# A change to a kernel

A Trainium2 kernel in Tile for eight cores. Each change is traced through the code before it is run; then its result is given, and at the end why.

## The inputs

From the reference program:

~~~python
D_MODEL = 2048
BATCH = 1
SEQ = 256
DEPTH = 1
MIX_WIDTH = D_MODEL
CONV_WIDTH = MIX_WIDTH // 2
CONV_GROUPS = 8
CONV_K = 3
ATTN_WIDTH = MIX_WIDTH - CONV_WIDTH
N_DIFF_HEADS = 8
DIFF_DK = ATTN_WIDTH // N_DIFF_HEADS // 2
DIFF_DV = 2 * DIFF_DK
FFN_DIM = 5632
Q_BLOCK = 128
EPS = 1e-6
IN_COLS = 3 * CONV_WIDTH + 3 * ATTN_WIDTH
kernel_name = "hybrid_conv_diffattn_macaron_block"
_drawn_inputs = setup_float32
def setup_float32(seed: int = 0) -> dict:
    key = jax.random.key(0)
    ks = jax.random.split(key, 20)
    f32 = jnp.float32
    def w(k, shape, fan_in):
        return jax.random.normal(k, shape, f32) * fan_in ** -0.5
    def gain(k, shape):
        return 1.0 + 0.05 * jax.random.normal(k, shape, f32)
    return {
        "x": jax.random.normal(ks[0], (BATCH, SEQ, D_MODEL), f32),
        "ffn1_norm": gain(ks[1], (DEPTH, D_MODEL)),
        "ffn1_w_gate": w(ks[2], (DEPTH, D_MODEL, FFN_DIM), D_MODEL),
        "ffn1_w_up": w(ks[3], (DEPTH, D_MODEL, FFN_DIM), D_MODEL),
        "ffn1_w_down": w(ks[4], (DEPTH, FFN_DIM, D_MODEL), FFN_DIM),
        "mix_norm": gain(ks[5], (DEPTH, D_MODEL)),
        "w_in": w(ks[6], (DEPTH, D_MODEL, IN_COLS), D_MODEL),
        "conv_w": w(ks[7], (DEPTH, CONV_K, CONV_WIDTH), CONV_K),
        "lambda_q1": 0.1 * jax.random.normal(ks[8], (DEPTH, DIFF_DK), f32),
        "lambda_k1": 0.1 * jax.random.normal(ks[9], (DEPTH, DIFF_DK), f32),
        "lambda_q2": 0.1 * jax.random.normal(ks[10], (DEPTH, DIFF_DK), f32),
        "lambda_k2": 0.1 * jax.random.normal(ks[11], (DEPTH, DIFF_DK), f32),
        "subln_w": gain(ks[12], (DEPTH, DIFF_DV)),
        "w_out": w(ks[13], (DEPTH, MIX_WIDTH, D_MODEL), MIX_WIDTH),
        "ffn2_norm": gain(ks[14], (DEPTH, D_MODEL)),
        "ffn2_w_gate": w(ks[15], (DEPTH, D_MODEL, FFN_DIM), D_MODEL),
        "ffn2_w_up": w(ks[16], (DEPTH, D_MODEL, FFN_DIM), D_MODEL),
        "ffn2_w_down": w(ks[17], (DEPTH, FFN_DIM, D_MODEL), FFN_DIM),
        "final_norm": gain(ks[18], (D_MODEL,)),
    }
def setup_float32(seed=0):
    import zlib
    import numpy as np
    out = dict(_drawn_inputs(seed))
    spreads = {}
    factors = {'lambda_k1': 8.0, 'lambda_q2': 8.0, 'subln_w': 2.925, 'ffn2_norm': 3.661}
    for name, (base, spread) in spreads.items():
        noise = np.random.default_rng([zlib.crc32(name.encode()), seed]).standard_normal(out[name].shape)
        drawn = base * np.exp(spread * noise) if base else spread * noise
        out[name] = __import__('jax').numpy.asarray(drawn.astype(out[name].dtype))
    for name, factor in factors.items():
        out[name] = (out[name] * factor).astype(out[name].dtype)
    return out
def setup_inputs():
    return {k: jnp.asarray(v).astype(jnp.bfloat16) for k, v in setup_float32(0).items()}
~~~

## The kernel

This version passes the check below. Parts that the changes do not touch are left out, as marked.

~~~python
import ml_dtypes
import numpy as np
from concourse import mybir
import concourse.bass as bass
ALL = [list(range(8))]
A8 = ("core_a", "core_b", "hbm")
F32 = mybir.dt.float32
BF = mybir.dt.bfloat16
I32 = mybir.dt.int32
ACTF = mybir.ActivationFunctionType
ALU = mybir.AluOpType
AX = mybir.AxisListType
ENG = mybir.EngineType
EPS = 1e-6
D = 2048
NK = 16
FF = 704
def input_shard_spec():
    return {
        "ffn1_w_gate": (None, None, A8),
        "ffn1_w_up": (None, None, A8),
        "ffn1_w_down": (None, A8, None),
        "w_in": (None, None, "core_a"),
        "w_out": (None, None, A8),
        "ffn2_w_gate": (None, None, A8),
        "ffn2_w_up": (None, None, A8),
        "ffn2_w_down": (None, None, A8),
    }
def _const_tables():
    t = np.zeros((128, 272), np.float32)
    t[:, 0:128] = np.eye(128)
    for p in range(128):
        t[p, 128 + p % 16] = 1.0
    q = np.arange(128)[:, None]
    k = np.arange(128)[None, :]
    t[:, 144:272] = np.where(k <= q, 0.0, -1e30)
    m = np.zeros((8, 128, 2), np.float32)
    m[:4, :, 0] = 1.0
    m[4:, :, 1] = 1.0
    return t.astype(ml_dtypes.bfloat16), m
class Event:
    def __init__(self):
        self.time = None
class Emitter:
    def __init__(self):
        self.t = 0.0
        self.c = 0.0
        self.eng = {}
        self.procs = []
        self.n = 0
    def spawn(self, gen, prio, at=None):
        self.n += 1
        self.procs.append([prio, self.n, self.t if at is None else at, gen])
    def left(self, more=0.0):
        return max(0.0, self.c + more - self.t)
    def run(self):
        while self.procs:
            def wake(p):
                if isinstance(p[2], Event):
                    return None if p[2].time is None else p[2].time
                return p[2]
            known = [(wake(p), p) for p in self.procs if wake(p) is not None]
            ready = [p for w, p in known if w <= self.t + 1e-9]
            if not ready:
                self.t = min(w for w, _ in known)
                continue
            p = min(ready, key=lambda p: (p[0], p[1]))
            self.c = self.t
            try:
                v = next(p[3])
            except StopIteration:
                self.procs.remove(p)
                continue
            p[2] = v if isinstance(v, Event) else self.t + v
class Timed:
    def __init__(self, em, eng, key, fixed, per):
        self.em, self.engine, self.key, self.fixed, self.per = em, eng, key, fixed, per
        em.eng[key] = 0.0
    def __getattr__(self, name):
        f = getattr(self.engine, name)
        def call(*a, **kw):
            r = f(*a, **kw)
            o = a[0] if a else kw["out"]
            if name == "tensor_reduce":
                o = a[1]
            n = 1
            for d in list(o.shape)[1:]:
                n *= int(d)
            em = self.em
            end = max(em.c + 0.12, em.eng[self.key]) + self.fixed + n * self.per
            em.eng[self.key] = em.c = end
            return r
        return call
HOP = 2.35
def kernel(tc, ins, outs):
    nc = tc.nc
    out = outs[0]
    em = Emitter()
    V = Timed(em, nc.vector, "V", 0.065, 1 / 960)
    S = Timed(em, nc.scalar, "S", 0.1, 1 / 1220)
    G, T = nc.gpsimd, nc.tensor
# ... lines 102 to 106 left out
    def sync_after(later, earlier):
        tc.add_manual_dep(later.ins, earlier.ins.name,
                          mybir.DependencyInfo(mybir.DependencyClass.Sync, mybir.DependencyReason.DATA),
                          reason="dma pacing")
# ... lines 111 to 117 left out
    ):
        def bank(h, name):
            print("PRED", name, round(em.t, 2))
            return pp.tile([128, 512], F32, tag=f"g{h}", name=name)
        def bank_bf(h, name):
            return pp.tile([128, 1024], BF, tag=f"g{h}", name=name)
        def obank(name):
            print("PRED", name, round(em.t, 2))
            return pp.tile([128, 512], F32, tag="o", name=name, bufs=2)
        def mm(o, lhsT, rhs, n, start, stop):
            T.matmul(o, lhsT=lhsT, rhs=rhs, start=start, stop=stop, skip_group_check=True)
            em.t += max(n, 50) / 1950.0
            em.c = em.t + 0.05
        def tr(o, in_, idn):
            T.transpose(o, in_, idn)
            em.t += 128 / 1950.0
            em.c = em.t + 0.05
        def hop():
            return em.left(HOP + (0.9 if clock[0] > em.c else 0.0))
        def until(t):
            return max(0.0, t - em.t)
        warm = cp.tile([128, 512], BF, name="warm")
        nc.vector.memset(warm[:], 0.0)
        tab = cp.tile([128, 272], BF, name="tab")
        vec1 = cp.tile([16, 128], BF, name="vec1")
# ... lines 143 to 145 left out
        ident = tab[:, 0:128]
        sel1 = tab[:, 128:144]
        cmask = tab[:, 144:272]
        big = [ap.tile([128, 6144], BF, name=f"big{h}") for h in range(2)]
        x_sb = [cp.tile([128, D], BF, name=f"x{h}") for h in range(2)]
# ... lines 151 to 154 left out
        fin_t = [ap.tile([128, 8, 129], F32, name=f"fin{h}") for h in range(2)]
# ... lines 156 to 162 left out
        def wload(out_ap, in_ap, nbytes, key=None, depth=3):
            d = nc.sync.dma_start(out=out_ap, in_=in_ap)
            if len(pace) >= depth + 6:
                sync_after(d, pace[-depth])
            pace.append(d)
            clock[0] += nbytes / 330e3
            if key is not None:
                arrive[key] = clock[0] + 1.0
            return d
        def load_gu(f, first=False):
# ... lines 173 to 175 left out
            for i in range(8):
                w = wp.tile([128, 2, 2, FF], BF, tag=f"gu{i}", name=f"gu{i}_{f}")
# ... lines 178 to 186 left out
        vecs = cp.tile([128, 128], BF, name="vecs")
# ... lines 188 to 195 left out
        selown = cp.tile([128, 16], BF, name="selown")
        nc.gpsimd.dma_start(out=selown[:], in_=tab_d[:, bass.ds(pid_g * 16, 16)])
        msk = cp.tile([128, 2], F32, name="msk")
        nc.gpsimd.dma_start(out=msk[:], in_=msk_d[bass.ds(pid_g, 1), :, :].rearrange("a p c -> (a p) c"))
        lamv = cp.tile([128, 4, 64], BF, name="lamv")
        for i, n in enumerate(["lambda_q1", "lambda_k1", "lambda_q2", "lambda_k2"]):
            nc.gpsimd.dma_start(out=lamv[:, i, :], in_=ins[n][:, :].to_broadcast([128, 64]))
        gfin = cp.tile([128, 256], BF, name="gfin")
        nc.gpsimd.dma_start(out=gfin[:],
                            in_=ins["final_norm"][bass.ds(pid_g * 256, 256)].unsqueeze(0).to_broadcast([128, 256]))
        wd1_t = wp.tile([128, 6, D], BF, tag="wd", name="wd1")
# ... lines 207 to 210 left out
        win = wp.tile([128, 4, 4, 3, 256], BF, name="win")
# ... lines 212 to 216 left out
        wo = wp.tile([128, 16, 256], BF, name="wo")
# ... lines 218 to 220 left out
        late = {}
        def load_wd2():
            w = wp.tile([128, 8, 6, 256], BF, tag="wd", name="wd2")
            v = ins["ffn2_w_down"][0]
            for r in range(8):
                wload(w[:, r, 0:5, :], v[r * FF:r * FF + 640, :].rearrange("(c p) n -> p c n", p=128), 128 * 5 * 512)
            wload(w[0:64, :, 5, :], v.rearrange("(r q) n -> q r n", q=FF)[640:704, :, :], 64 * 8 * 512, ("wd2", 0))
            return w
        ones_f = cp.tile([128, 128], F32, name="ones_f")
        nc.vector.memset(ones_f[:], 1.0)
        g1T = cp.tile([128, 16], F32, name="g1T")
        epsD = cp.tile([128, 1], F32, name="epsD")
        nc.vector.memset(epsD[:], EPS)
        gT = cp.tile([128, 32], F32, name="gT")
        sel25 = cp.tile([128, 16], BF, name="sel25")
        qz = [ap.tile([128, 2, 2, 128], BF, name=f"qz{h}") for h in range(2)]
        aT1 = [ap.tile([128, 6, 128], BF, tag=f"aT{h}", name=f"aT_{h}") for h in range(2)]
# ... lines 238 to 240 left out
        kT = ap.tile([128, 2, 256], BF, name="kT")
        u = ap.tile([128, 2, 258], BF, name="u")
        G.memset(u[:], 0.0)
        v_sb = [ap.tile([128, 2, 128], BF, name=f"v{h}") for h in range(2)]
        rB = {(n, h): ap.tile([128, 128], F32, name=f"rB_{n}{h}") for n in ("x", "f1", "mx") for h in range(2)}
        rc = {(n, h): ap.tile([128, 1], F32, name=f"rc_{n}{h}") for n in ("x", "mx") for h in range(2)}
        ssr = [ap.tile([8, 128], F32, name=f"ssr{h}") for h in range(2)]
        x2 = [ap.tile([128, 2, 128], F32, name=f"x2_{h}") for h in range(2)]
        xtok = [ap.tile([128, 256], F32, name=f"xtok{h}") for h in range(2)]
        xres = [ap.tile([128, 8, 2, 16], F32, name=f"xres{h}") for h in range(2)]
        def warmup(n):
            wb = obank("warm_ps")
            for i in range(n):
                T.matmul(wb[:, 0:256], lhsT=warm[:, 0:128], rhs=warm[:, 0:256], start=True, stop=True, skip_group_check=True)
        warmup(10)
        ps = bank_bf(1, "ps_vec1")
        T.transpose(ps[:, 0:16], vec1[:], ident[0:16, 0:16])
        V.tensor_copy(g1T[:], ps[:, 0:16])
        def rsqrt(dst, src, n, p, w, nm):
            xs = sp.tile([128, 16], F32, tag="nr_x", name=f"nrx_{nm}")[0:p, 0:w]
            t = sp.tile([128, 16], F32, tag="nr_t", name=f"nrt_{nm}")[0:p, 0:w]
            V.tensor_scalar(xs, src, 1.0 / n, EPS, op0=ALU.mult, op1=ALU.add)
            V.tensor_scalar(dst.bitcast(I32), xs.bitcast(I32), -0.5, float(0x5F3759DF), op0=ALU.mult, op1=ALU.add)
            for _ in range(2):
                V.tensor_tensor(t, dst, dst, op=ALU.mult)
                V.scalar_tensor_tensor(t, t, -0.5, xs, op0=ALU.mult, op1=ALU.mult)
                V.scalar_tensor_tensor(dst, t, 1.5, dst, op0=ALU.add, op1=ALU.mult)
        gmix = cp.tile([128, NK, 16], F32, name="gmix")
        lr = cp.tile([128, 8], F32, name="lr")
        nlam = cp.tile([128, 1], F32, name="nlam")
        subl = cp.tile([128, 1], F32, name="subl")
        cdiag = cp.tile([128, 3, 2, 128], BF, name="cdiag")
        identf = cp.tile([128, 128], F32, name="identf")
        def late_consts():
            ps = pp.tile([128, 1024], BF, tag="o", name="ps_vec", bufs=2)
            T.transpose(ps[:, 0:128], vecs[:], ident)
            V.tensor_copy(gT[:], ps[:, 0:32])
            V.tensor_copy(gmix[:], gT[:, 0:16].unsqueeze(2).to_broadcast([128, NK, 16]))
            lp = sp.tile([128, 2, 64], F32, name="lp", bufs=1)
            V.tensor_tensor(lp[:, 0, :], lamv[:, 0, :], lamv[:, 1, :], op=ALU.mult)
            V.tensor_tensor(lp[:, 1, :], lamv[:, 2, :], lamv[:, 3, :], op=ALU.mult)
            V.tensor_reduce(lr[:, 0:2], lp[:], axis=AX.X, op=ALU.add)
            S.activation(lr[:, 2:4], lr[:, 0:2], ACTF.Exp)
            V.tensor_scalar(nlam[:], lr[:, 3:4], lr[:, 2:3], -0.2, op0=ALU.subtract, op1=ALU.add)
            V.tensor_scalar(subl[:], gT[:, 18:19], msk[:, 1:2], 0.8, op0=ALU.mult, op1=ALU.mult)
            for k in range(3):
                for i in range(2):
                    V.tensor_scalar(cdiag[:, k, i, :], ident, gT[:, 20 + 2 * k + i:21 + 2 * k + i], msk[:, 0:1],
                                    op0=ALU.mult, op1=ALU.mult)
            V.tensor_copy(identf[:], ident)
            V.tensor_scalar(sel25[:], sel1, 0.25, None, op0=ALU.mult)
        def spread(n, h):
            dg = sp.tile([128, 128], F32, tag="dgf", name=f"dgf_{n}{h}")
            V.tensor_scalar(dg[:], ident, rc[(n, h)][:, 0:1], None, op0=ALU.mult)
            yield em.left()
            b = obank(f"sp_{n}{h}")
            mm(b[:, 0:128], ones_f[:], dg[:], 512, True, True)
            V.tensor_copy(rB[(n, h)][:], b[:, 0:128])
        hT1 = {}
        ht_ready = {}
        def first_norm(h):
            x = x_sb[h]
            hT = sp.tile([128, NK, 128], BF, tag="part", bufs=3, name=f"hT1_{h}")
            hT1[h] = hT
            ss = sp.tile([128, 8], F32, tag="ss", name=f"ss{h}")
            for q4 in range(4):
                ps = bank_bf(h, f"psx{h}{q4}")
                for c in range(4):
                    c2 = q4 * 4 + c
                    tr(ps[:, c * 128:c * 128 + 128], x[:, c2 * 128:c2 * 128 + 128], ident)
                V.tensor_tensor(hT[:, 4 * q4:4 * q4 + 4, :], ps[:, 0:512].rearrange("p (c t) -> p c t", c=4),
                                g1T[:, 4 * q4:4 * q4 + 4].unsqueeze(2).to_broadcast([128, 4, 128]), op=ALU.mult)
                ht_ready[(h, q4)] = em.c
                if q4 % 2 == 0:
                    em.c = em.t
                    j1 = sp.tile([128, 512], F32, tag="th", name=f"j1{h}{q4}")
                    S.activation(j1[:].bitcast(BF), x[:, 512 * q4:512 * q4 + 1024], ACTF.Square, accum_out=ss[:, q4:q4 + 1])
                yield 0
            def stats():
                V.tensor_tensor(ss[:, 4:5], ss[:, 0:1], ss[:, 2:3], op=ALU.add)
                rsqrt(rc[("x", h)][:], ss[:, 4:5], D, 128, 1, f"x{h}")
                yield from spread("x", h)
            em.spawn(stats(), 0, at=em.t + 3.0)
        def swiglu_evac(g, u_, r, dst, p, w, nm):
            rb = r[0:p, :] if w == 128 else r[0:p, :].unsqueeze(1).to_broadcast([p, w // 128, 128])
            def v3(a):
                return a if w == 128 else a.rearrange("p (c t) -> p c t", t=128)
            tm = sp.tile([128, 512], F32, tag="tm", name=f"tm_{nm}")[0:p, 0:w]
            th = sp.tile([128, 512], F32, tag="th", name=f"th_{nm}")[0:p, 0:w]
            V.tensor_tensor(v3(tm), v3(g), rb, op=ALU.mult)
            S.activation(th, tm, ACTF.Tanh, scale=0.5)
            V.scalar_tensor_tensor(tm, th, 1.0, tm, op0=ALU.add, op1=ALU.mult)
            V.tensor_tensor(dst, v3(tm), v3(u_), op=ALU.mult)
        def gate_up1(h):
            w, aT, f = gu1, aT1[h], "ffn1"
            while (h, 3) not in ht_ready:
                yield 0.05
            t = hT1[h]
            r_ = rB[("x", h)]
            b0, b1, b2 = bank(h, f"g_f1{h}"), bank(h, f"u_f1{h}"), bank(h, f"t_f1{h}")
            b3 = obank(f"v_f1{h}")
            for k in range(NK):
                ta = max(arrive[(f, "gu", k // 2)], ht_ready[(h, k // 4)] + 0.1)
                if ta > em.t:
                    yield ta - em.t
                wk, r = w[k // 2][:, k % 2, :, :], t[:, k, :]
                for m in range(10):
                    if m < 8:
                        gu_, i = m // 4, m % 4
                        o, l = (b0, b1)[gu_][:, i * 128:i * 128 + 128], wk[:, gu_, i * 128:i * 128 + 128]
                    else:
                        i = m - 8
                        o, l = b2[:, i * 128:i * 128 + 128], wk[:, i, 512:640]
                    mm(o, l, r, 128, k == 0 and m in (0, 4, 8), k == NK - 1)
                    if m in (3, 7, 9):
                        yield 0
            c0 = em.c
            swiglu_evac(b0[:], b1[:], r_, aT[:, 0:4, :], 128, 512, f"a_f1{h}")
            em.c = c0
            swiglu_evac(b2[:, 0:128], b2[:, 128:256], r_, aT[:, 4, :], 128, 128, f"b_f1{h}")
            for k in range(NK):
                wk, r = w[k // 2][:, k % 2, :, :], t[:, k, :]
                for i in range(2):
                    mm(b3[64 * i:64 * i + 64, 0:128], wk[:, i, 640:704], r, 64, k == 0, k == NK - 1)
            swiglu_evac(b3[0:64, 0:128], b3[64:128, 0:128], r_, aT[0:64, 5, :], 64, 128, f"c_f1{h}")
            late[("a_ready", h)] = em.c
            yield 0
        def gate_up2(h, send):
            w, aT, f = late["gu"], aT1[h], "ffn2"
            t = hag2[h]
            r_ = rB[("mx", h)]
            for g in range(2):
                b = bank(h, f"gu{g}_f2{h}")
                for k in range(NK):
                    ta = arrive[(f, "gu", k // 2)]
                    if ta > em.t:
                        yield ta - em.t
                    wk, r = w[k // 2][:, k % 2, :, :], t[:, k // 2, (k % 2) * 128:(k % 2) * 128 + 128]
                    for gu_ in range(2):
                        for i in range(2):
                            c = 2 * g + i
                            mm(b[:, gu_ * 256 + i * 128:gu_ * 256 + i * 128 + 128], wk[:, gu_, c * 128:c * 128 + 128], r,
                               128, k == 0 and gu_ == 0 and i == 0, k == NK - 1)
                    yield 0
                swiglu_evac(b[:, 0:256], b[:, 256:512], r_, aT[:, 2 * g:2 * g + 2, :], 128, 256, f"g{g}_f2{h}")
            send(0)
            b = bank(h, f"gu2_f2{h}")
            for k in range(NK):
                wk, r = w[k // 2][:, k % 2, :, :], t[:, k // 2, (k % 2) * 128:(k % 2) * 128 + 128]
                for i in range(2):
                    mm(b[:, i * 128:i * 128 + 128], wk[:, i, 512:640], r, 128, k == 0 and i == 0, k == NK - 1)
                if k % 2:
                    yield 0
            swiglu_evac(b[:, 0:128], b[:, 128:256], r_, aT[:, 4, :], 128, 128, f"b_f2{h}")
            b3 = bank(h, f"gu3_f2{h}")
            for k in range(NK):
                wk, r = w[k // 2][:, k % 2, :, :], t[:, k // 2, (k % 2) * 128:(k % 2) * 128 + 128]
                for i in range(2):
                    mm(b3[64 * i:64 * i + 64, 0:128], wk[:, i, 640:704], r, 64, k == 0, k == NK - 1)
            swiglu_evac(b3[0:64, 0:128], b3[64:128, 0:128], r_, aT[0:64, 5, :], 64, 128, f"c_f2{h}")
            send(1)
            yield 0
        def down1(h, part):
            aT = aT1[h]
            r_ = rc[("x", h)][:, 0:1]
            def one(b, n, k):
                p = 64 if k == 5 else 128
                mm(b[:], aT[0:p, k, :], wd1_t[0:p, k, n * 512:n * 512 + 512], 512, k == 0, k == 5)
            def evac(b, n):
                sl = slice(n * 512, n * 512 + 512)
                if n == 3:
                    S.activation(part[:, 1536:1792], b[:, 0:256], ACTF.Copy, scale=r_)
                    V.tensor_scalar(part[:, 1792:2048], b[:, 256:512], r_, None, op0=ALU.mult)
                elif n == 1:
                    V.tensor_scalar(part[:, sl], b[:], r_, None, op0=ALU.mult)
                else:
                    S.activation(part[:, sl], b[:], ACTF.Copy, scale=r_)
            if h == 0:
                yield until(late[("a_ready", h)])
                bs = [bank(h, f"o{n}_f1{h}") for n in range(2)] + [obank(f"o{n}_f1{h}") for n in range(2, 4)]
                for k in range(4):
                    ta = arrive[("wd1", k)]
                    if ta > em.t:
                        yield ta - em.t
                    for n in range(4):
                        one(bs[n], n, k)
                        yield 0
                ta = arrive[("wd1", 5)]
                if ta > em.t:
                    yield ta - em.t
                for n in range(4):
                    one(bs[n], n, 4)
                    one(bs[n], n, 5)
                    evac(bs[n], n)
                    late[("p_ready", h)] = em.c
                    yield 0
            else:
                yield until(late[("a_ready", h)])
                for n in range(4):
                    b = obank(f"o{n}_f1{h}")
                    for k in range(6):
                        one(b, n, k)
                        if k % 2 == 1 and k < 5:
                            yield 0
                    evac(b, n)
                    late[("p_ready", h)] = em.c
                    yield 0
        with tc.collective(
            replica_groups=ALL,
            shared_outs=[t[:] for t in big + fin_t + ssr + xres] + [rB[("f1", h)][:] for h in range(2)],
            sems=20,
        ) as cc:
            sems = list(cc.sems)
            def xchg(dst, src, **kw):
                s1 = sems.pop()
                inc = cc.remote_dma_broadcast_einops(dst, src, remote_sem=s1, **kw)
                cc.wait_inc(s1, inc, acquire=[dst])
            def f1_exchange(h):
                nm = f"f1{h}"
                part = late[("part", h)]
                r = rcv[h]
                xchg(r, part[:], rearrange="R (S t) f -> S (R t) f")
                b = bank(h, f"red_{nm}")
                xs = x_sb[h]
                for c in range(NK):
                    mm(b[:, c * 16:c * 16 + 16], xs[:, c * 128:c * 128 + 128], selown[:], 16, c == 0, False)
                em.c = late[("p_ready", h)]
                yield hop()
                for c in range(NK):
                    mm(b[:, c * 16:c * 16 + 16], r[:, c * 128:c * 128 + 128], sel25[:], 16, False, c == NK - 1)
                hh = sp.tile([128, 256], BF, tag="hh", name=f"hh_{nm}")
                V.tensor_tensor(hh[:], b[:, 0:256], gmix[:].rearrange("p c t -> p (c t)"), op=ALU.mult)
                xchg(hag1[h], hh[:], repeat="R p f -> S p R f")
                c0 = em.c
                y = sp.tile([128, 256], F32, tag="y1", name=f"y_{nm}")
                V.tensor_copy(y[:], b[:, 0:256])
                sq = sp.tile([128, 256], F32, tag="sq", name=f"sq_{nm}")
                S.activation(sq[:], b[:, 0:256], ACTF.Square)
                rd = sp.tile([128, 16], F32, tag="rd", name=f"rd_{nm}")
                V.tensor_reduce(rd[:], sq[:].rearrange("p (c t) -> p t c", t=16), axis=AX.X, op=ALU.add)
                def stats():
                    yield 0
                    b2 = obank(f"st_{nm}")
                    mm(b2[:, 0:16], ones_f[:], rd[:], 100, True, True)
                    se = sp.tile([128, 16], F32, tag="se", name=f"se_{nm}")
                    rsqrt(se[:], b2[:, 0:16], D, 128, 16, nm)
                    xchg(rB[("f1", h)][:].rearrange("p (r t) -> p r t", r=8), se[:], repeat="R p f -> S p R f")
                    xchg(xres[h][:].rearrange("p r i t -> p r (i t)"), y[:].rearrange("p (s f) -> p s f", s=8),
                         rearrange="R p S f -> S p R f")
                em.spawn(stats(), 0, at=em.c)
                em.c = c0
                yield hop()
            def attn_head(h, i, fin, ob, vr):
# ... lines 494 to 496 left out
                for c2 in range(2):
                    o = sb[:, c2 * 256:c2 * 256 + nk]
                    mm(o, q[:, i, c2, :], kT[:, i, 0:nk], nk, c2 == 0, False)
                    mm(sb[:, c2 * 256 + nk - 128:c2 * 256 + nk], ident, cmask, 128, False, c2 == 1)
                mx = sp.tile([128, 8], F32, tag=f"mx{i}", name=f"mx{h}{i}")
                pr_ = sp.tile([128, 2, 256], BF, tag=f"pr{i}", name=f"pr{h}{i}", bufs=1)
                dg = sp.tile([128, 2, 128], BF, tag=f"dg{i}", name=f"dg{h}{i}", bufs=1)
                V.tensor_reduce(mx[:, 0:2], sb[:].rearrange("p (c k) -> p c k", c=2)[:, :, 0:nk], axis=AX.X, op=ALU.max,
                                negate=True)
                for c2 in range(2):
# ... lines 507 to 517 left out
                aTb = sp.tile([128, 2, 128], BF, tag=f"aTb{i}", name=f"aTb{h}{i}", bufs=1)
# ... lines 519 to 528 left out
            def mixer(h):
# ... lines 530 to 533 left out
                P0 = sp.tile([128, 2, 128], F32, tag="P0", name=f"P0_{h}")
                vT = sp.tile([128, 2, 128], BF, tag="vT", name=f"vT_{h}")
                ob = []
                tk = slice(h * 128, h * 128 + 128)
                vr = Event()
                fins = [Event(), Event()]
                def tile_mm(j, i, o, st):
                    ta = arrive[("win", j)]
                    if ta > em.t:
                        yield ta - em.t
                    for k in range(NK):
                        mm(o, win[:, k // 4, k % 4, j, i * 128:i * 128 + 128], t[:, :, k * 16:k * 16 + 16], 128,
                           st and k == 0, k == NK - 1)
                        if k % 4 == 3:
                            yield 0
                for i in range(2):
                    for j in range(2):
                        yield from tile_mm(j, i, pb[i][:, j * 128:j * 128 + 128], j == 0)
                    src = pb[i][:, 0:128]
                    for c2 in range(2):
                        pr = slice(64 * c2, 64 * c2 + 64)
                        V.scalar_tensor_tensor(q[pr, i, c2, :], src[pr, :], 0.125, r_[pr, :], op0=ALU.mult, op1=ALU.mult)
                    V.tensor_tensor(kT[:, i, tk], pb[i][:, 128:256], r_[:], op=ALU.mult)
                    em.spawn(attn_head(h, i, fins[i], ob, vr), 1 + h, at=em.c)
                    V.tensor_tensor(P0[:, i, :], src, r_[:], op=ALU.mult)
                for i in range(2):
                    yield from tile_mm(2, i, pb[2][:, i * 128:i * 128 + 128], i == 0)
                V.tensor_tensor(vT[:], pb[2][:, 0:256].rearrange("p (i t) -> p i t", i=2),
                                r_[:].unsqueeze(1).to_broadcast([128, 2, 128]), op=ALU.mult)
                yield em.left()
                pv = bank_bf(h, f"pv{h}")
                for i in range(2):
                    tr(pv[:, i * 128:i * 128 + 128], vT[:, i, :], ident)
                S.copy(v_sb[h][:], pv[:, 0:256].rearrange("p (i t) -> p i t", i=2))
                V.tensor_tensor(u[:, :, 2 + h * 128:130 + h * 128], kT[:, :, tk], vT[:], op=ALU.mult)
                vr.time = em.c
                yield em.left()
                bc = bank(h, f"cv{h}")
                for i in range(2):
                    for k in range(3):
                        mm(bc[:, i * 128:i * 128 + 128], cdiag[:, k, i, :],
                           u[:, i, h * 128 + k:h * 128 + k + 128], 128, i == 0 and k == 0, k == 2)
                yc = sp.tile([128, 256], F32, tag="yc", name=f"yc_{h}")
                V.tensor_tensor(yc[:], P0[:].rearrange("p i t -> p (i t)"), bc[:, 0:256], op=ALU.mult)
                for i in range(2):
                    yield fins[i]
                os_ = sp.tile([128, 256], BF, tag="os", name=f"os{h}")
                jq = sp.tile([128, 256], F32, tag="sq", name=f"jq{h}")
                st = sp.tile([128, 8], F32, tag="st", name=f"st{h}")
                ob = ob[0]
                for i in range(2):
                    S.activation(jq[:, i * 128:i * 128 + 128], ob[:, i * 128:i * 128 + 128], ACTF.Square,
                                 accum_out=st[:, i:i + 1])
                c0 = em.c
                S.copy(os_[:], ob[:, 0:256])
                em.c = c0
                rsqrt(st[:, 4:6], st[:, 0:2], 128, 128, 2, f"at{h}")
                dr = sp.tile([128, 2, 128], BF, tag="dr", name=f"dr{h}")
                for i in range(2):
                    V.tensor_scalar(dr[:, i, :], ident, st[:, 4 + i:5 + i], None, op0=ALU.mult)
                yield em.left()
                bt = bank(h, f"bt{h}")
                for i in range(2):
                    mm(bt[:, i * 128:i * 128 + 128], os_[:, i * 128:i * 128 + 128], dr[:, i, :], 128, i == 0, True)
                yT = sp.tile([128, 256], BF, tag="yT", name=f"yT{h}")
                V.scalar_tensor_tensor(yT[:], bt[:, 0:256], subl[:, 0:1], yc[:], op0=ALU.mult, op1=ALU.add)
                xchg(yag[h], yT[:], repeat="R p f -> S p R f")
                yield hop()
                bx = bank(h, f"wo{h}")
                for k in range(NK):
                    for i in range(2):
                        mm(bx[:, i * 128:i * 128 + 128], wo[:, k, i * 128:i * 128 + 128],
                           yag[h][:, k // 2, (k % 2) * 128:(k % 2) * 128 + 128], 128, k == 0 and i == 0, k == NK - 1)
                    if k % 4 == 3:
                        yield 0
# ... lines 609 to 611 left out
                hh = sp.tile([128, 256], BF, tag="hh", name=f"hh_mx{h}")
                V.tensor_scalar(hh[:, 0:128], x2[h][:, 0, :], gT[:, 16:17], None, op0=ALU.mult)
                S.activation(hh[:, 128:256], x2[h][:, 1, :], ACTF.Copy, scale=gT[:, 17:18])
                c0 = em.c
                xchg(hag2[h], hh[:], repeat="R p f -> S p R f")
                sq = sp.tile([128, 256], F32, tag="sq", name=f"sq_mx{h}")
                S.activation(sq[:], x2[h][:].rearrange("p i t -> p (i t)"), ACTF.Square)
                def stats():
                    b = obank(f"ssp{h}")
                    for i in range(2):
                        mm(b[0:1, 0:128], ones_f[:, 0:1], sq[:, i * 128:i * 128 + 128], 512, i == 0, i == 1)
                    row = sp.tile([1, 128], F32, tag="row", name=f"row{h}")
                    V.tensor_copy(row[:], b[0:1, 0:128])
                    xchg(ssr[h][:], row[:], repeat="R t f -> S (R t) f")
                    yield hop()
                    b = obank(f"ssc{h}")
                    mm(b[:, 0:1], ssr[h][:], ones_f[0:8, 0:1], 64, True, True)
                    rsqrt(rc[("mx", h)][:], b[:, 0:1], D, 128, 1, f"mx{h}")
                    yield from spread("mx", h)
                    yield 1.0
                    b = obank(f"xt{h}")
                    for i in range(2):
                        T.transpose(b[:, i * 128:i * 128 + 128], x2[h][:, i, :], identf[:])
                    S.copy(xtok[h][:], b[:, 0:256])
                    V.tensor_scalar(rc[("mx", h)][:], rc[("mx", h)][:], 0.25, None, op0=ALU.mult)
                em.spawn(stats(), 0, at=em.c)
                em.c = c0
                yield hop()
            gu1_done = [Event(), Event()]
            dn1_done = [Event(), Event()]
            gu2_done = [Event(), Event()]
            def half(h):
                em.spawn(first_norm(h), 1 + h, at=3.4 + 4.5 * h)
                yield 3.6 + 4.5 * h
                yield from gate_up1(h)
                gu1_done[h].time = em.t
                if h == 1:
                    clock[0] = max(clock[0], em.t)
                    late["gu"] = load_gu("ffn2")
                part = sp.tile([128, D], BF, tag="part", bufs=3, name=f"part_f1{h}")
                late[("part", h)] = part
                yield from down1(h, part)
                if h == 1:
                    clock[0] = max(clock[0], em.t)
                    late["wd"] = load_wd2()
                yield from f1_exchange(h)
                yield from mixer(h)
                def send(piece):
                    c = slice(0, 4) if piece == 0 else slice(4, 6)
                    dst = aag[h][:, :, 0:512] if piece == 0 else aag[h][:, :, 512:768]
                    xchg(dst, aT1[h][:, c, :].rearrange("p c t -> p (c t)"), repeat="R p f -> S p R f")
                yield from gate_up2(h, send)
                gu2_done[h].time = em.t
                if h == 0:
                    yield gu2_done[1]
                yield max(0.0, arrive[("wd2", 0)] - em.t)
                if h == 1:
                    nc.scalar.preload_act_table(ACTF.Sqrt)
                w = late["wd"]
                bd = obank(f"dn{h}")
                for c in range(6):
                    p = 64 if c == 5 else 128
                    for r in range(8):
                        mm(bd[:, 0:256], aag[h][0:p, r, c * 128:c * 128 + 128], w[0:p, r, c, :], 256,
                           c == 0 and r == 0, c == 5 and r == 7)
                        if r % 4 == 3:
                            yield 0
                x3 = sp.tile([128, 256], F32, tag="y1", name=f"x3_{h}")
                V.scalar_tensor_tensor(x3[:], bd[:, 0:256], rc[("mx", h)][:, 0:1], xtok[h][:], op0=ALU.mult, op1=ALU.add)
                msg = sp.tile([128, 129], F32, tag="msg", name=f"msg{h}")
                jq = sp.tile([128, 256], F32, tag="sq", name=f"jf{h}")
                S.activation(jq[:], x3[:], ACTF.Square, accum_out=msg[:, 128:129])
                V.tensor_tensor(msg[:, 0:128].bitcast(BF), x3[:], gfin[:], op=ALU.mult)
                f = fin_t[h]
                xchg(f[:], msg[:], repeat="R p f -> S p R f")
                yield hop()
                rf = sp.tile([128, 4], F32, tag="rf", name=f"rf{h}")
                V.tensor_reduce(rf[:, 0:1], f[:, :, 128:129].rearrange("p r f -> p (r f)"), axis=AX.X, op=ALU.add)
                S.activation(rf[:, 1:2], rf[:, 0:1], ACTF.Sqrt, scale=1.0 / D, bias=epsD[:, 0:1])
                V.reciprocal(rf[:, 2:3], rf[:, 1:2])
                fo = sp.tile([128, 8, 256], BF, tag="part", bufs=3, name=f"fo{h}")
# ... lines 693 to 699 left out
            def consts():
                yield 14.0
                late_consts()
# ... lines 703 to 707 left out
~~~

## The check

Each version is built for the chip and then run in the instruction-level simulator with its race detector on. The run must end, and the outputs must be finite and agree with the reference within bounds. A version can fail by a data race, a semaphore race, a deadlock, NaN or inf, wrong values, a read of memory that it has not written, or a refusal by the build. The simulator fills memory that was never written with NaN and refuses most reads of bytes that still belong to an earlier tile. Tile gives a tile its slot at its first write; tiles of one tag take their slots in the order in which the code first writes them, while other ready work may be reordered; a deadlock over slots is found when the kernel is built.

## Change 1, to the kernel above

~~~diff
--- before.py
+++ after.py
@@ -51,6 +51,8 @@
     def spawn(self, gen, prio, at=None):
         self.n += 1
         self.procs.append([prio, self.n, self.t if at is None else at, gen])
+    def prio(self, v):
+        self.cur[0] = v
     def left(self, more=0.0):
         return max(0.0, self.c + more - self.t)
     def run(self):
@@ -66,6 +68,7 @@
                 continue
             p = min(ready, key=lambda p: (p[0], p[1]))
             self.c = self.t
+            self.cur = p
             try:
                 v = next(p[3])
             except StopIteration:
@@ -252,19 +255,25 @@
             wb = obank("warm_ps")
             for i in range(n):
                 T.matmul(wb[:, 0:256], lhsT=warm[:, 0:128], rhs=warm[:, 0:256], start=True, stop=True, skip_group_check=True)
-        warmup(10)
-        ps = bank_bf(1, "ps_vec1")
-        T.transpose(ps[:, 0:16], vec1[:], ident[0:16, 0:16])
-        V.tensor_copy(g1T[:], ps[:, 0:16])
+        warmup(12)
+        def load_g1():
+            ps = bank_bf(1, "ps_vec1")
+            T.transpose(ps[:, 0:16], vec1[:], ident[0:16, 0:16])
+            V.tensor_copy(g1T[:], ps[:, 0:16])
         def rsqrt(dst, src, n, p, w, nm):
             xs = sp.tile([128, 16], F32, tag="nr_x", name=f"nrx_{nm}")[0:p, 0:w]
             t = sp.tile([128, 16], F32, tag="nr_t", name=f"nrt_{nm}")[0:p, 0:w]
             V.tensor_scalar(xs, src, 1.0 / n, EPS, op0=ALU.mult, op1=ALU.add)
+            yield em.left()
             V.tensor_scalar(dst.bitcast(I32), xs.bitcast(I32), -0.5, float(0x5F3759DF), op0=ALU.mult, op1=ALU.add)
+            yield em.left()
             for _ in range(2):
                 V.tensor_tensor(t, dst, dst, op=ALU.mult)
+                yield em.left()
                 V.scalar_tensor_tensor(t, t, -0.5, xs, op0=ALU.mult, op1=ALU.mult)
+                yield em.left()
                 V.scalar_tensor_tensor(dst, t, 1.5, dst, op0=ALU.add, op1=ALU.mult)
+                yield em.left()
         gmix = cp.tile([128, NK, 16], F32, name="gmix")
         lr = cp.tile([128, 8], F32, name="lr")
         nlam = cp.tile([128, 1], F32, name="nlam")
@@ -289,6 +298,7 @@
                                     op0=ALU.mult, op1=ALU.mult)
             V.tensor_copy(identf[:], ident)
             V.tensor_scalar(sel25[:], sel1, 0.25, None, op0=ALU.mult)
+        rbev = {(n, h): Event() for n in ("x", "f1", "mx", "tok") for h in range(2)}
         def spread(n, h):
             dg = sp.tile([128, 128], F32, tag="dgf", name=f"dgf_{n}{h}")
             V.tensor_scalar(dg[:], ident, rc[(n, h)][:, 0:1], None, op0=ALU.mult)
@@ -296,6 +306,7 @@
             b = obank(f"sp_{n}{h}")
             mm(b[:, 0:128], ones_f[:], dg[:], 512, True, True)
             V.tensor_copy(rB[(n, h)][:], b[:, 0:128])
+            rbev[(n, h)].time = em.c
         hT1 = {}
         ht_ready = {}
         def first_norm(h):
@@ -308,35 +319,44 @@
                 for c in range(4):
                     c2 = q4 * 4 + c
                     tr(ps[:, c * 128:c * 128 + 128], x[:, c2 * 128:c2 * 128 + 128], ident)
+                if h == 0 and q4 == 0:
+                    load_g1()
                 V.tensor_tensor(hT[:, 4 * q4:4 * q4 + 4, :], ps[:, 0:512].rearrange("p (c t) -> p c t", c=4),
                                 g1T[:, 4 * q4:4 * q4 + 4].unsqueeze(2).to_broadcast([128, 4, 128]), op=ALU.mult)
                 ht_ready[(h, q4)] = em.c
-                if q4 % 2 == 0:
-                    em.c = em.t
-                    j1 = sp.tile([128, 512], F32, tag="th", name=f"j1{h}{q4}")
-                    S.activation(j1[:].bitcast(BF), x[:, 512 * q4:512 * q4 + 1024], ACTF.Square, accum_out=ss[:, q4:q4 + 1])
+                em.c = em.t
+                j1 = sp.tile([128, 256], F32, tag="sq", name=f"j1{h}{q4}")
+                S.activation(j1[:].bitcast(BF), x[:, 512 * q4:512 * q4 + 512], ACTF.Square, accum_out=ss[:, q4:q4 + 1])
                 yield 0
             def stats():
-                V.tensor_tensor(ss[:, 4:5], ss[:, 0:1], ss[:, 2:3], op=ALU.add)
-                rsqrt(rc[("x", h)][:], ss[:, 4:5], D, 128, 1, f"x{h}")
+                V.tensor_reduce(ss[:, 4:5], ss[:, 0:4], axis=AX.X, op=ALU.add)
+                yield from rsqrt(rc[("x", h)][:], ss[:, 4:5], D, 128, 1, f"x{h}")
                 yield from spread("x", h)
             em.spawn(stats(), 0, at=em.t + 3.0)
-        def swiglu_evac(g, u_, r, dst, p, w, nm):
+        def swiglu_evac(*a):
+            ev = Event()
+            em.spawn(swiglu_gen(ev, *a), 0, at=em.c)
+            return ev
+        def swiglu_gen(ev, g, u_, r, dst, p, w, nm):
+            yield rbev[r]
+            r = rB[r]
             rb = r[0:p, :] if w == 128 else r[0:p, :].unsqueeze(1).to_broadcast([p, w // 128, 128])
             def v3(a):
                 return a if w == 128 else a.rearrange("p (c t) -> p c t", t=128)
-            tm = sp.tile([128, 512], F32, tag="tm", name=f"tm_{nm}")[0:p, 0:w]
-            th = sp.tile([128, 512], F32, tag="th", name=f"th_{nm}")[0:p, 0:w]
+            tm = sp.tile([128, w], F32, tag=f"tm{w}", name=f"tm_{nm}", bufs=3)[0:p, :]
+            th = sp.tile([128, w], F32, tag=f"th{w}", name=f"th_{nm}", bufs=3)[0:p, :]
             V.tensor_tensor(v3(tm), v3(g), rb, op=ALU.mult)
             S.activation(th, tm, ACTF.Tanh, scale=0.5)
+            yield em.left()
             V.scalar_tensor_tensor(tm, th, 1.0, tm, op0=ALU.add, op1=ALU.mult)
             V.tensor_tensor(dst, v3(tm), v3(u_), op=ALU.mult)
+            ev.time = em.c
         def gate_up1(h):
             w, aT, f = gu1, aT1[h], "ffn1"
             while (h, 3) not in ht_ready:
                 yield 0.05
             t = hT1[h]
-            r_ = rB[("x", h)]
+            r_ = ("x", h)
             b0, b1, b2 = bank(h, f"g_f1{h}"), bank(h, f"u_f1{h}"), bank(h, f"t_f1{h}")
             b3 = obank(f"v_f1{h}")
             for k in range(NK):
@@ -354,21 +374,24 @@
                     mm(o, l, r, 128, k == 0 and m in (0, 4, 8), k == NK - 1)
                     if m in (3, 7, 9):
                         yield 0
-            c0 = em.c
-            swiglu_evac(b0[:], b1[:], r_, aT[:, 0:4, :], 128, 512, f"a_f1{h}")
-            em.c = c0
-            swiglu_evac(b2[:, 0:128], b2[:, 128:256], r_, aT[:, 4, :], 128, 128, f"b_f1{h}")
+            evs = [swiglu_evac(b0[:, 256 * g:256 * g + 256], b1[:, 256 * g:256 * g + 256], r_, aT[:, 2 * g:2 * g + 2, :],
+                               128, 256, f"a{g}_f1{h}") for g in range(2)]
+            evs.append(swiglu_evac(b2[:, 0:128], b2[:, 128:256], r_, aT[:, 4, :], 128, 128, f"b_f1{h}"))
             for k in range(NK):
                 wk, r = w[k // 2][:, k % 2, :, :], t[:, k, :]
                 for i in range(2):
                     mm(b3[64 * i:64 * i + 64, 0:128], wk[:, i, 640:704], r, 64, k == 0, k == NK - 1)
-            swiglu_evac(b3[0:64, 0:128], b3[64:128, 0:128], r_, aT[0:64, 5, :], 64, 128, f"c_f1{h}")
-            late[("a_ready", h)] = em.c
-            yield 0
+            evs.append(swiglu_evac(b3[0:64, 0:128], b3[64:128, 0:128], r_, aT[0:64, 5, :], 64, 128, f"c_f1{h}"))
+            for e in evs:
+                yield e
+        def after(evs, f, *a):
+            for e in evs if isinstance(evs, tuple) else (evs,):
+                yield e
+            f(*a)
         def gate_up2(h, send):
             w, aT, f = late["gu"], aT1[h], "ffn2"
             t = hag2[h]
-            r_ = rB[("mx", h)]
+            r_ = ("mx", h)
             for g in range(2):
                 b = bank(h, f"gu{g}_f2{h}")
                 for k in range(NK):
@@ -382,8 +405,8 @@
                             mm(b[:, gu_ * 256 + i * 128:gu_ * 256 + i * 128 + 128], wk[:, gu_, c * 128:c * 128 + 128], r,
                                128, k == 0 and gu_ == 0 and i == 0, k == NK - 1)
                     yield 0
-                swiglu_evac(b[:, 0:256], b[:, 256:512], r_, aT[:, 2 * g:2 * g + 2, :], 128, 256, f"g{g}_f2{h}")
-            send(0)
+                ev = swiglu_evac(b[:, 0:256], b[:, 256:512], r_, aT[:, 2 * g:2 * g + 2, :], 128, 256, f"g{g}_f2{h}")
+            em.spawn(after(ev, send, 0), 0)
             b = bank(h, f"gu2_f2{h}")
             for k in range(NK):
                 wk, r = w[k // 2][:, k % 2, :, :], t[:, k // 2, (k % 2) * 128:(k % 2) * 128 + 128]
@@ -391,14 +414,14 @@
                     mm(b[:, i * 128:i * 128 + 128], wk[:, i, 512:640], r, 128, k == 0 and i == 0, k == NK - 1)
                 if k % 2:
                     yield 0
-            swiglu_evac(b[:, 0:128], b[:, 128:256], r_, aT[:, 4, :], 128, 128, f"b_f2{h}")
+            ev1 = swiglu_evac(b[:, 0:128], b[:, 128:256], r_, aT[:, 4, :], 128, 128, f"b_f2{h}")
             b3 = bank(h, f"gu3_f2{h}")
             for k in range(NK):
                 wk, r = w[k // 2][:, k % 2, :, :], t[:, k // 2, (k % 2) * 128:(k % 2) * 128 + 128]
                 for i in range(2):
                     mm(b3[64 * i:64 * i + 64, 0:128], wk[:, i, 640:704], r, 64, k == 0, k == NK - 1)
-            swiglu_evac(b3[0:64, 0:128], b3[64:128, 0:128], r_, aT[0:64, 5, :], 64, 128, f"c_f2{h}")
-            send(1)
+            ev2 = swiglu_evac(b3[0:64, 0:128], b3[64:128, 0:128], r_, aT[0:64, 5, :], 64, 128, f"c_f2{h}")
+            em.spawn(after((ev1, ev2), send, 1), 0)
             yield 0
         def down1(h, part):
             aT = aT1[h]
@@ -416,7 +439,6 @@
                 else:
                     S.activation(part[:, sl], b[:], ACTF.Copy, scale=r_)
             if h == 0:
-                yield until(late[("a_ready", h)])
                 bs = [bank(h, f"o{n}_f1{h}") for n in range(2)] + [obank(f"o{n}_f1{h}") for n in range(2, 4)]
                 for k in range(4):
                     ta = arrive[("wd1", k)]
@@ -435,7 +457,6 @@
                     late[("p_ready", h)] = em.c
                     yield 0
             else:
-                yield until(late[("a_ready", h)])
                 for n in range(4):
                     b = obank(f"o{n}_f1{h}")
                     for k in range(6):
@@ -483,10 +504,11 @@
                     b2 = obank(f"st_{nm}")
                     mm(b2[:, 0:16], ones_f[:], rd[:], 100, True, True)
                     se = sp.tile([128, 16], F32, tag="se", name=f"se_{nm}")
-                    rsqrt(se[:], b2[:, 0:16], D, 128, 16, nm)
+                    yield from rsqrt(se[:], b2[:, 0:16], D, 128, 16, nm)
                     xchg(rB[("f1", h)][:].rearrange("p (r t) -> p r t", r=8), se[:], repeat="R p f -> S p R f")
                     xchg(xres[h][:].rearrange("p r i t -> p r (i t)"), y[:].rearrange("p (s f) -> p s f", s=8),
                          rearrange="R p S f -> S p R f")
+                    rbev[("f1", h)].time = em.c + 1.4
                 em.spawn(stats(), 0, at=em.c)
                 em.c = c0
                 yield hop()
@@ -550,6 +572,7 @@
                     for j in range(2):
                         yield from tile_mm(j, i, pb[i][:, j * 128:j * 128 + 128], j == 0)
                     src = pb[i][:, 0:128]
+                    yield rbev[("f1", h)]
                     for c2 in range(2):
                         pr = slice(64 * c2, 64 * c2 + 64)
                         V.scalar_tensor_tensor(q[pr, i, c2, :], src[pr, :], 0.125, r_[pr, :], op0=ALU.mult, op1=ALU.mult)
@@ -587,7 +610,7 @@
                 c0 = em.c
                 S.copy(os_[:], ob[:, 0:256])
                 em.c = c0
-                rsqrt(st[:, 4:6], st[:, 0:2], 128, 128, 2, f"at{h}")
+                yield from rsqrt(st[:, 4:6], st[:, 0:2], 128, 128, 2, f"at{h}")
                 dr = sp.tile([128, 2, 128], BF, tag="dr", name=f"dr{h}")
                 for i in range(2):
                     V.tensor_scalar(dr[:, i, :], ident, st[:, 4 + i:5 + i], None, op0=ALU.mult)
@@ -626,7 +649,7 @@
                     yield hop()
                     b = obank(f"ssc{h}")
                     mm(b[:, 0:1], ssr[h][:], ones_f[0:8, 0:1], 64, True, True)
-                    rsqrt(rc[("mx", h)][:], b[:, 0:1], D, 128, 1, f"mx{h}")
+                    yield from rsqrt(rc[("mx", h)][:], b[:, 0:1], D, 128, 1, f"mx{h}")
                     yield from spread("mx", h)
                     yield 1.0
                     b = obank(f"xt{h}")
@@ -634,6 +657,7 @@
                         T.transpose(b[:, i * 128:i * 128 + 128], x2[h][:, i, :], identf[:])
                     S.copy(xtok[h][:], b[:, 0:256])
                     V.tensor_scalar(rc[("mx", h)][:], rc[("mx", h)][:], 0.25, None, op0=ALU.mult)
+                    rbev[("tok", h)].time = em.c
                 em.spawn(stats(), 0, at=em.c)
                 em.c = c0
                 yield hop()
@@ -654,12 +678,15 @@
                 if h == 1:
                     clock[0] = max(clock[0], em.t)
                     late["wd"] = load_wd2()
+                em.prio(0)
                 yield from f1_exchange(h)
+                em.prio(1 + h)
                 yield from mixer(h)
                 def send(piece):
                     c = slice(0, 4) if piece == 0 else slice(4, 6)
                     dst = aag[h][:, :, 0:512] if piece == 0 else aag[h][:, :, 512:768]
                     xchg(dst, aT1[h][:, c, :].rearrange("p c t -> p (c t)"), repeat="R p f -> S p R f")
+                em.prio(5 + h)
                 yield from gate_up2(h, send)
                 gu2_done[h].time = em.t
                 if h == 0:
@@ -676,6 +703,7 @@
                            c == 0 and r == 0, c == 5 and r == 7)
                         if r % 4 == 3:
                             yield 0
+                yield rbev[("tok", h)]
                 x3 = sp.tile([128, 256], F32, tag="y1", name=f"x3_{h}")
                 V.scalar_tensor_tensor(x3[:], bd[:, 0:256], rc[("mx", h)][:, 0:1], xtok[h][:], op0=ALU.mult, op1=ALU.add)
                 msg = sp.tile([128, 129], F32, tag="msg", name=f"msg{h}")
~~~

### Trace

1. The hunks in order.
 - `Emitter.prio` and `self.cur = p`: build-time process order only.
 - `warmup(12)`; `load_g1()` holds the ps_vec1 transpose (tag g1) and the write of g1T.
 - `rsqrt` becomes a generator (tags nr_x, nr_t).
 - `rbev` events for x, f1, mx, tok; `spread` sets one.
 - `first_norm`: calls `load_g1` at h 0, q4 0; j1 is now [128,256] F32 in tag sq; four partial sums in ss[:, 0:4]; a reduce.
 - `swiglu_evac` spawns `swiglu_gen`; tags tm256, tm128, th256, th128, three slots each.
 - `gate_up1`: four evacuations, then waits on their events. `after` is new.
 - `gate_up2`: sends run as spawned processes.
 - `down1`: the a_ready waits go.
 - f1 stats, `mixer`, mx stats: `yield from rsqrt`; rbev f1 and tok set; the mixer waits on f1.
 - `half`: priorities 0, 1+h, 5+h; a wait on tok before x3.

2. Emitter. `em.prio(0)` runs inside half's `next(p[3])`, so `self.cur` is half's own list and item 0 is replaced. Nested `yield from` leaves the process unchanged. A process waiting on an Event is listed only once its time is set. Could every process wait, making `min` empty? The x and mx events are set at the end of `spread`, f1 and tok inside their stats, and each evacuation event at the end of `swiglu_gen`. None of these setters waits on a process that waits for it: mx stats need x2 and hops, f1 stats need rd and a bank. That suspicion has no printed cycle behind it.

3. g1T. Who writes it before the first read? At h=0, q4=0 the four `tr` calls fill psx00, then `load_g1()` writes ps_vec1 and `V.tensor_copy(g1T[:], ps[:, 0:16])`, then the multiply reads g1T. `first_norm(1)` starts at 7.9 against 3.4, so its first multiply is emitted later. `ps` inside `load_g1` is local, so psx00 keeps its name. `late_consts` reads gT, not g1T.

4. Squares. j1 has 256 F32, as BF 512 columns; x supplies `512 * q4:512 * q4 + 512`. q4 = 0, 1, 2, 3 covers 0 to 2047 and writes ss columns 0, 1, 2, 3. The reduce over `ss[:, 0:4]` reads exactly the four written columns, and stats is spawned after the q4=3 write. The sum is over the full D.

5. `rsqrt` as a generator: a plain call would emit nothing. The printed callers are the x stats, f1 stats, mixer and mx stats; all four now say `yield from`. Left-out lines of `attn_head`, `half` and `mixer` are not guessed at; the printed diff shows no caller remaining.
 Interleaving: each call writes its own xs and then its own t. Can slots lock? A holder's remaining operations need its xs, its t and dst. To lock, a later call must write its t before an earlier one while its xs waits for that earlier one, with all nr_x slots held. An earlier call starts its steps first, and each step yields `em.left()`, a fraction of a microsecond, which lets the earlier one run. Three calls in flight plus an overtaking would be needed. Unlikely, not strictly excluded.

6. `swiglu_gen` operands. With w=256, `tm` is [128,256], `v3` gives [128,2,128], rb broadcasts to [128,2,128], dst is `aT[:, 2 * g:2 * g + 2, :]`. For g=0, columns 0:256 of b0 and b1 go to chunks 0, 1; for g=1, 256:512 to chunks 2, 3. With p=64, w=128: tm[0:64], r[0:64], `b3[64:128, 0:128]`. Each Vector operation has at most one PSUM input, as the Trainium skill's PSUM page requires. All four F32 tags have three slots: 2 × 3 × (1024 + 512) = 9216 bytes, replacing 512-wide tm and th of 2048 bytes a slot; growth is small. tm and th are first written with no yield between them, so the two rings advance in one order.

7. Does rB hold its data at the read? `yield rbev[r]` precedes the first multiply, and `spread` emits `V.tensor_copy(rB[(n, h)][:], ...)` before setting the event. The reader follows its writer in the emission, so Tile sees a read after a write.
 For f1, `rbev[("f1", h)].time` is set after `xchg(rB[("f1", h)]...)`, whose `wait_inc` acquires rB. The mixer waits before its reads of `r_`.

8. gate_up1 into down1. The a_ready time is gone. `for e in evs: yield e` waits for all four evacuations, chunks 0:2, 2:4, 4, 5, before down1 emits a matmul from aT. rc x is read in down1; it was written before spread, which those events already follow. No printed reader of a_ready is left.

9. `send(0)`. It sends chunks 0 to 3, yet `ev` is only the g=1 event. May it be emitted before g=0's dst? g=0 is spawned first with prio 0, some 64 matmuls (64 × 128/1950 = 4.2 µs) earlier. If both wait on mx, the pair is ordered by (prio, n), so g=0 emits tm and th first; g=1's V and S times follow through `em.eng`, so g=0 wakes no later and wins ties. g=0's last multiply is emitted before g=1's event is set. `send(1)` waits on ev1 and ev2, which cover chunks 4 and 5.

10. The down matmuls against the spawned sends. `bd` reads `aag[h]`; unless the acquiring `wait_inc` is emitted earlier, nothing orders that read. h=0 waits for `gu2_done[1]`, long after.
 For h=1: g=1's evacuation comes before 32 matmuls of gu2 (2.1 µs, yields at odd k) and 32 of gu3 (1.05 µs). At prio 0 against 6, `send(0)` is emitted about 1 to 1.5 µs after g=1, ahead of `bd` c=0. Is mx set by then? The stats need one matmul pair, a hop of 2.35 to 3.25, eight Vector steps and spread, roughly 6 to 7 µs; gate_up2 starts after one hop and g=0 and g=1 take 8.4 µs more. Yes.
 `send(1)`: its evacuation starts 0.05 µs after gu3; two phases and the event take about 1.5 µs with bd yielding every 4 matmuls (0.52 µs). c=4 is reached after 32 × 256/1950 = 4.2 µs. The acquire of `aag[1][:, :, 512:768]` precedes its first read by more than 2 µs of emitter time. The order is built from modelled times, not from an event, but it is deterministic at the build.

11. Exchanges. Per half: rcv, hag1, rB, xres, yag, hag2, ssr, two aag, fin make 10; both halves 20, matching `sems=20`. Each keeps a separate semaphore, and every core builds the same order. A send of aag still depends on rB mx, hence on every core's ssr, hence on its x2, so the cross-core dependence is intact.

12. PSUM slots. Tag g{h} shows four banks gu0 to gu3 in gate_up2; if it has three slots, gu3 needs gu0's evacuation, whose mx matmul is emitted well before gu3 by step 10. On tag o, dn0 and dn1 may both be held; if xt1 came later it would wait for dn0, whose x3 needs only half 0's tok. The holder dn0 does not depend on xt1 by data.

13. Weighing. No certain fault was found. Possible ones are a slot lock among the rsqrt tiles (step 5) and the timed order of step 10. The riskiest access is `aag[1][0:p, r, c * 128:...]` at c=4, closed by `em.spawn(after((ev1, ev2), send, 1), 0)` running at prio 0 more than 2 µs ahead. The forecast is that the version passes.

Verdict before the run: it passes the check (chance of passing: 80 in 100).

### Result

The version passed the check.

## Why change 1 passed

A near version deadlocked:

~~~text
concourse.bass_interp.DeadlockException: Deadlock detected!
Tile tm_c_f10_673 (needed by I-675, InstTensorTensor from kernel.py::85) is waiting for a slot of tag 'tm' of pool 'sp' (bufs=2); all of that tag's slots are held by tm_a_f10_661, tm_b_f10_665.
Tile gu0_ffn2_878 (needed by I-879, InstDMACopy from kernel.py::167) is waiting for a slot of tag 'gu0' of pool 'wp' (bufs=1); all of that tag's slots are held by gu0_ffn1_130.
If the tiles on a line above must be live at the same time, raise bufs= for their tag or give some of them another tag.
[cut]
~~~

From that version to this one (the hunks that bear on the fault; 9 others are left out):

~~~diff
--- before.py
+++ after.py
@@ -338,9 +339,11 @@
             return ev
         def swiglu_gen(ev, g, u_, r, dst, p, w, nm):
+            yield rbev[r]
+            r = rB[r]
             rb = r[0:p, :] if w == 128 else r[0:p, :].unsqueeze(1).to_broadcast([p, w // 128, 128])
             def v3(a):
                 return a if w == 128 else a.rearrange("p (c t) -> p c t", t=128)
-            tm = sp.tile([128, 512], F32, tag="tm", name=f"tm_{nm}")[0:p, 0:w]
-            th = sp.tile([128, 512], F32, tag="th", name=f"th_{nm}")[0:p, 0:w]
+            tm = sp.tile([128, w], F32, tag=f"tm{w}", name=f"tm_{nm}", bufs=3)[0:p, :]
+            th = sp.tile([128, w], F32, tag=f"th{w}", name=f"th_{nm}", bufs=3)[0:p, :]
             V.tensor_tensor(v3(tm), v3(g), rb, op=ALU.mult)
             S.activation(th, tm, ACTF.Tanh, scale=0.5)
@@ -372,5 +375,6 @@
                     if m in (3, 7, 9):
                         yield 0
-            evs = [swiglu_evac(b0[:], b1[:], r_, aT[:, 0:4, :], 128, 512, f"a_f1{h}")]
+            evs = [swiglu_evac(b0[:, 256 * g:256 * g + 256], b1[:, 256 * g:256 * g + 256], r_, aT[:, 2 * g:2 * g + 2, :],
+                               128, 256, f"a{g}_f1{h}") for g in range(2)]
             evs.append(swiglu_evac(b2[:, 0:128], b2[:, 128:256], r_, aT[:, 4, :], 128, 128, f"b_f1{h}"))
             for k in range(NK):
~~~

The likeliest break was a slot lock among the evacuations that are now spawned. `gate_up1` spawns all but the last, issues 32 matmuls with no yield, and spawns the last. On its next yield the ready `swiglu_gen` processes each emit their `tm` and `th` writes and stop at `yield em.left()`, before the `tm` tile's last accesses.

In the near version three such tiles shared one `tm` tag. `tm_a`'s Vector and Scalar work ends about 1.36 µs later on the emitter's clock, but `tm_c` starts about 0.05 µs later. So the first write of a third `tm` was emitted while two were unfinished. The message says this: `tm_c_f10_673`, needed by I-675, waits for a slot of tag 'tm' (bufs=2) held by `tm_a_f10_661` and `tm_b_f10_665`. That Vector issue order then kept the releasing operations behind I-675 is likely; the message is cut. The `gu0_ffn2_878` line looks like a consequence, also likely.

Here `tag=f"tm{w}"` with `bufs=3` and the split evacuation put two tiles in tm256 and two in tm128 per half, so within one half neither needs a third unfinished slot; an overlap of the two halves is not counted here. `yield rbev[r]` precedes the tile's first write, so a waiting evacuation holds none. The rule (where an engine's issue order keeps the releasing operations behind the new tile's first write, a tag needs as many slots as tiles begun and unfinished) comes from the code and the message. Each change alone was not run.

On a chip. No chip run of this version is shown, and a pass in the simulator leaves that open.

The trace in hindsight. The forecast was right. Steps 6 and 7 decided it only in part: step 6 named the three slots, step 7 the wait on `rbev`, but neither counted evacuations in flight against slots.

Step 5 is false: "Three calls in flight plus an overtaking would be needed." The near message shows three tiles of a two-slot tag locking with no overtaking: a and b held, c waiting. The pass settles steps 5 and 10's doubts for this build only. The recounted figures hold: 9216 bytes, 4.2, 2.1, 1.05 and 8.4 µs, ten semaphores per half. Step 10's "about 1 to 1.5 µs" for `send(0)` is too low: the constants in `Timed` give about 1.8 µs for a 256-wide evacuation, still less than the 3.15 µs of matmuls before `bd`. Step 12 guessed at the slot count of tag `g{h}`, which is not printed, and step 5 set unseen lines of `attn_head` aside.

To carry over. When straight-line code becomes a process that can yield between a tile's first write and its last access, count how many such processes can be begun and unfinished at once, and compare that with the tag's `bufs`.
